# A change to a kernel

A Trainium2 kernel in Tile. Each change is traced through the code before it is run; then its result is given, and at the end why.

## The inputs

From the reference program:

~~~python
D_MODEL = 1024
BATCH = 1
SEQ = 256
DEPTH = 1
GRID_W = 64
CTX_LEN = 256
HGRN_HEADS = 4
HGRN_DK = 128
HGRN_DV = 128
HGRN_W = HGRN_HEADS * HGRN_DK
GLA_HEADS = 4
GLA_DK = 64
GLA_DV = 128
GLA_WK = GLA_HEADS * GLA_DK
GLA_WV = GLA_HEADS * GLA_DV
GLA_GATE_RANK = 16
GLA_GATE_NORMALIZER = 16.0
CHUNK = 64
IN_SIZES = (HGRN_W, HGRN_W, HGRN_W, HGRN_W, HGRN_W,
            GLA_WK, GLA_WK, GLA_WV, GLA_GATE_RANK, GLA_GATE_RANK, GLA_WV,
            D_MODEL, D_MODEL)
IN_DIM = sum(IN_SIZES)
N_EXPERTS = 32
TOP_K = 4
D_EXPERT = 1024
SWIGLU_LIMIT = 7.0
SWIGLU_ALPHA = 1.702
MOE_BLOCK = 256
NORM_EPS = 1e-6
kernel_name = "hybrid_hgrn2_gla_moe_prefix_dit"
_drawn_inputs = setup_inputs
def setup_inputs(seed: int = 0) -> dict:
    key = jax.random.key(seed)
    ks = jax.random.split(key, 27)
    nrm = lambda k, shape, s: jax.random.normal(k, shape, jnp.float32) * s
    gain = lambda k, shape: 1.0 + 0.02 * jax.random.normal(k, shape, jnp.float32)
    D, E, F = D_MODEL, N_EXPERTS, D_EXPERT
    return {
        "x": nrm(ks[0], (BATCH, SEQ, D), 1.0),
        "c": nrm(ks[1], (BATCH, D), 1.0),
        "ctx": nrm(ks[2], (BATCH, CTX_LEN, D), 1.0),
        "c_ctx": nrm(ks[3], (D,), 1.0),
        "w_ada": nrm(ks[4], (DEPTH, D, 6 * D), 0.5 * D ** -0.5),
        "b_ada": nrm(ks[5], (DEPTH, 6 * D), 0.01),
        "g_pre_mix": gain(ks[6], (DEPTH, D)),
        "g_post_mix": gain(ks[7], (DEPTH, D)),
        "g_pre_ffn": gain(ks[8], (DEPTH, D)),
        "g_post_ffn": gain(ks[9], (DEPTH, D)),
        "w_in": nrm(ks[10], (DEPTH, D, IN_DIM), D ** -0.5),
        "hgrn_lb": nrm(ks[11], (DEPTH + 1, 2, HGRN_W), 0.1),
        "hgrn_norm_w": gain(ks[12], (DEPTH, HGRN_DV)),
        "gla_gk_w2": nrm(ks[13], (DEPTH, 2, GLA_GATE_RANK, GLA_WK), GLA_GATE_RANK ** -0.5),
        "gla_gk_b": nrm(ks[14], (DEPTH, 2, GLA_WK), 0.1),
        "gla_norm_w": gain(ks[15], (DEPTH, GLA_DV)),
        "w_up_a": nrm(ks[16], (DEPTH, HGRN_W, D), HGRN_W ** -0.5),
        "w_up_b": nrm(ks[17], (DEPTH, GLA_WV, D), GLA_WV ** -0.5),
        "w_o": nrm(ks[18], (DEPTH, D, D), D ** -0.5),
        "w_router": nrm(ks[19], (DEPTH, D, E), D ** -0.5),
        "b_router": nrm(ks[20], (DEPTH, E), 0.01),
        "w_gate": nrm(ks[21], (DEPTH, E, D, F), D ** -0.5),
        "b_gate": nrm(ks[22], (DEPTH, E, F), 0.01),
        "w_up": nrm(ks[23], (DEPTH, E, D, F), D ** -0.5),
        "b_up": nrm(ks[24], (DEPTH, E, F), 0.01),
        "w_down": nrm(ks[25], (DEPTH, E, F, D), F ** -0.5),
        "b_down": nrm(ks[26], (DEPTH, E, D), 0.01),
    }
def setup_inputs(seed=0):
    import zlib
    import numpy as np
    out = dict(_drawn_inputs(seed))
    spreads = {}
    factors = {'g_post_mix': 4.354,
     'g_post_ffn': 8.0,
     'hgrn_norm_w': 7.767,
     'gla_norm_w': 4.674,
     'b_router': 2.9,
     'b_gate': 8.0,
     'b_up': 8.0,
     'b_down': 8.0}
    for name, (base, spread) in spreads.items():
        noise = np.random.default_rng([zlib.crc32(name.encode()), seed]).standard_normal(out[name].shape)
        drawn = base * np.exp(spread * noise) if base else spread * noise
        out[name] = __import__('jax').numpy.asarray(drawn.astype(out[name].dtype))
    for name, factor in factors.items():
        out[name] = (out[name] * factor).astype(out[name].dtype)
    return out
~~~

## The kernel

This version passes the check below. Parts that the changes do not touch are left out, as marked.

~~~python
from contextlib import ExitStack
import concourse.bass as bass
import concourse.tile as tile
from concourse import mybir
from concourse.masks import make_identity
from concourse._compat import with_exitstack
F32 = mybir.dt.float32
F32R = mybir.dt.float32r
I32 = mybir.dt.int32
U32 = mybir.dt.uint32
AF = mybir.ActivationFunctionType
ALU = mybir.AluOpType
AX = mybir.AxisListType
ENG = mybir.EngineType
PSUM = bass.MemoryType.PSUM
P = 128
D = 1024
KT = D // P
L = 256
T = 512
NB = T // P
EPS = 1e-6
NE = 32
SLOTS = 64
NG = 2
UNIT = 2048
RING_A = 3
RING_B = 7
RING_C = 6
C_QA, C_ZF, C_ZB, C_IA, C_OGA, C_QB, C_VB, C_R, C_OGB, C_MGA, C_MGB = (
# ... lines 31 to 40 left out
):
    nc = tc.nc
    dbg = dbg or (lambda name, ap: None)
    def bcast_row(ap, n):
        return bass.AP(tensor=ap.tensor, offset=ap.offset, ap=[[0, P], [1, n]])
    def mm(o, a, b, start, stop):
        nc.tensor.matmul(o, lhsT=a, rhs=b, start=start, stop=stop, skip_group_check=True)
    def mm3(o, a, b, start, stop):
        mm(o, a[0], b[0], start, False)
        mm(o, a[0], b[1], False, False)
        mm(o, a[1], b[0], False, stop)
    def tr(o, i, n=P):
        nc.tensor.transpose(o, i, ident[:n, :n])
    const = ctx.enter_context(tc.tile_pool(name="const", bufs=1, side="left"))
    rings = [ctx.enter_context(tc.tile_pool(name="ring_a", bufs=RING_A, side="left"))]
    slots = [0] * RING_A
    scan_ctx = ExitStack()
    scan = scan_ctx.enter_context(tc.tile_pool(name="scan", bufs=1, side="left"))
    mix_ctx = ExitStack()
    mix = mix_ctx.enter_context(tc.tile_pool(name="mix", bufs=1, side="right"))
    ps_ctx = ExitStack()
    pb = ps_ctx.enter_context(tc.tile_pool(name="pb", bufs=3, space=PSUM))
    px = ps_ctx.enter_context(tc.tile_pool(name="px", bufs=2, space=PSUM))
    psc = ps_ctx.enter_context(tc.tile_pool(name="psc", bufs=1, space=PSUM))
    po = ps_ctx.enter_context(tc.tile_pool(name="po", bufs=2, space=PSUM))
    stream = []
    loaded = {}
    at = {"load": 0, "take": 0, "done": 0, "turn": 0}
    def cols(key, w, c0, n=256):
        stream.append((key, w[:, c0:c0 + n].rearrange("(kt p) n -> p kt n", p=P)))
    def rows_(key, w, k0, n):
        stream.append((key, w[k0 * P:(k0 + n) * P, :].rearrange("(kt p) n -> p kt n", p=P)))
    def load_more():
        while at["load"] < min(at["done"] + len(slots), len(stream)):
            key, src = stream[at["load"]]
            pool = rings[slots[at["turn"] % len(slots)]]
            at["turn"] += 1
            t = pool.tile([P, UNIT], F32, name="wt")
            v = t.rearrange("p (k n) -> p k n", k=src.shape[1])
            nc.sync.dma_start(v, src)
            loaded[key] = v
            at["load"] += 1
    def grow(name, n):
        rings.append(ctx.enter_context(tc.tile_pool(name=name, bufs=n, side="left")))
        slots[:] = [len(rings) - 1] * n + slots[at["turn"] % len(slots):] + slots[:at["turn"] % len(slots)]
        at["turn"] = 0
    def take(key, hold=False):
        assert stream[at["take"]][0] == key, (stream[at["take"]][0], key)
        if not hold:
            at["done"] = at["take"]
        load_more()
        at["take"] += 1
        return loaded.pop(key)
    def both(name, w, c0):
        for h in range(2):
            cols(f"{name}{h}", w, c0 + 256 * h)
# ... lines 97 to 125 left out
        for nm, w in (("g", w_gate), ("u", w_up), ("d", w_down)):
            for k in range(4):
                rows_(f"{nm}{e}{k}", w[0, e], 2 * k, 2)
    rows = scan.tile([100, P], F32, name="rows")
# ... lines 130 to 134 left out
    x_sb = mix.tile([P, 2, D], F32, name="v_a")
    ctx_sb = mix.tile([P, 2, D], F32, name="v_b")
# ... lines 137 to 141 left out
    ident = const.tile([P, P], F32, name="ident")
    make_identity(nc, ident)
    ones = const.tile([P, P], F32, name="ones")
    nc.vector.memset(ones, 1.0)
    half = const.tile([P, 8], F32, name="half")
    nc.vector.memset(half, -0.5)
    mask_f = scan.tile([P, P], F32, name="mask_f")
    mask_b = scan.tile([P, P], F32, name="mask_b")
# ... lines 150 to 153 left out
    sel2 = const.tile([P, 2], F32, name="sel2")
# ... lines 155 to 157 left out
    rmask = scan.tile([P, T], F32, name="rmask")
    nc.vector.memset(rmask, 1.0)
    nc.vector.memset(rmask.rearrange("p (b t) -> p b t", t=P)[:, :, 0:1], 0.0)
    hmask = scan.tile([P, 2], F32, name="hmask")
    nc.vector.tensor_reduce(hmask, ident.rearrange("p (h j) -> p h j", h=2), axis=AX.X, op=ALU.add)
    pm = [scan.tile([P, 4, P], F32, name=f"pm{d}") for d in range(2)]
    for d in range(2):
        nc.gpsimd.memset(pm[d], 0.0)
    def rsqrt_mean(dst, ss, n):
        nc.vector.tensor_scalar(dst, ss, 1.0 / n, EPS, op0=ALU.mult, op1=ALU.add)
        nc.gpsimd.tensor_tensor(dst, dst, half[:, :dst.shape[1]], op=ALU.pow)
    par_ps = px.tile([P, 4, P], F32, name="px")
    tr(par_ps[:, 0, 0:100], rows, 100)
    par = const.tile([P, 100], F32, name="par")
# ... lines 172 to 174 left out
    cst = const.tile([P, KT, 32], F32, name="cst")
    nc.gpsimd.memset(cst, 0.0)
    csig = const.tile([P, 16], F32, name="csig")
# ... lines 178 to 181 left out
    xn_t = [scan.tile([P, KT // 2, T], F32, name=nm) for nm in ("lf", "cum")]
    for i in range(4):
        src = (x_sb if i < 2 else ctx_sb)[:, i % 2]
        xn = mix.tile([P, D], F32, name="xn", bufs=2)
        ss = const.tile([P, 1], F32, name="ss", bufs=4)
        nc.scalar.activation(xn, src, AF.Square, accum_out=ss)
        rs = const.tile([P, 1], F32, name="rs", bufs=4)
        rsqrt_mean(rs, ss, D)
        nc.vector.tensor_scalar(xn, src, rs, None, op0=ALU.mult)
        for g in range(2):
            pt = px.tile([P, 4, P], F32, name="px")
# ... lines 193 to 199 left out
    mod = const.tile([P, 48, 2], F32, name="mod")
    def ada_rows(j):
        ps = pb.tile([P, 512], F32, name="pb")
        for h in range(2):
            w = take(f"ada{j}{h}")
            for k in range(KT):
                g = 32 * (k % 4)
                mm(ps[g:g + 32, h * 256:(h + 1) * 256], cst[:, k, :], w[:, k, :], k < 4, k >= 4)
        ar = mix.tile([P, 512], F32, name="ar", bufs=2)
        nc.scalar.copy(ar, ps)
        return ar
    def ada_cols(j):
        ar = ada_rows(j)
        pc = px.tile([P, 4, P], F32, name="px")
        for cc in range(4):
            mm(pc[:, cc, 0:2], ar[:, cc * P:(cc + 1) * P], sel2, True, True)
        nc.vector.tensor_tensor(mod[:, 4 * j:4 * j + 4, :], pc[:, :, 0:2],
                                bada_t[:, 4 * j:4 * j + 4].unsqueeze(2).to_broadcast([P, 4, 2]), op=ALU.add)
    def ada_bcast(j, dst, gain):
        ar = ada_rows(j)
        pg = pb.tile([P, 512], F32, name="pb")
        mm(pg, sel2[:, 0:1].to_broadcast([P, P]), ar, True, True)
        s = slice(512 * (j % 2), 512 * (j % 2) + 512)
        br = mix.tile([P, 512], F32, name="ar", bufs=2)
        nc.scalar.dma_start(br, bcast_row(b_ada[0, 512 * j:512 * (j + 1)], 512))
        gr = mix.tile([P, D], F32, name="xn", bufs=2)[:, :512]
        nc.scalar.dma_start(gr, bcast_row(gain[0, s], 512))
        nc.vector.tensor_add(br, pg, br)
        nc.gpsimd.tensor_mul(dst[:, s], br, gr)
    for j in range(4):
        ada_cols(j)
    a1 = const.tile([P, KT, 2], F32, name="a1")
    nc.vector.scalar_tensor_tensor(a1, mod[:, 8:16, :], 1.0, gpre_t.unsqueeze(2).to_broadcast([P, KT, 2]),
                                   op0=ALU.add, op1=ALU.mult)
    h_hi = [mix.tile([P, KT, L], F32R, name=f"h_hi{s}") for s in range(2)]
    h_lo = [mix.tile([P, KT, L], F32R, name=f"h_lo{s}") for s in range(2)]
# ... lines 236 to 243 left out
    lmax = const.tile([P, 8], F32, name="lmax")
    nc.vector.tensor_max(lmax, lbv[:, 0], lbv[:, 1])
    lexp = const.tile([P, 2, 8], F32, name="lexp")
    nc.vector.tensor_sub(lexp, lbv, lmax.unsqueeze(1).to_broadcast([P, 2, 8]))
    nc.scalar.activation(lexp, lexp, AF.Exp)
    lsum = const.tile([P, 8], F32, name="lsum")
    nc.vector.tensor_add(lsum, lexp[:, 0], lexp[:, 1])
    nc.vector.reciprocal(lsum, lsum)
    lb = const.tile([P, 8], F32, name="lb")
    oml = const.tile([P, 8], F32, name="oml")
    nc.vector.tensor_mul(lb, lexp[:, 0], lsum)
    nc.vector.tensor_scalar(oml, lb, -1.0, 1.0, op0=ALU.mult, op1=ALU.add)
    def split(src):
        kk, n = src.shape[1:]
        pairs = []
        for k0 in range(0, kk, kk // 2):
            hi, lo = (mix.tile([P, kk // 2, n], F32R, name=nm, bufs=3) for nm in ("whi", "wlo"))
            s = src[:, k0:k0 + kk // 2]
            nc.scalar.copy(hi, s)
            nc.vector.tensor_sub(lo, s, hi.bitcast(F32))
            pairs += [(hi[:, k], lo[:, k]) for k in range(kk // 2)]
        return pairs
    def proj_t(key, both_streams, evac):
        w = split(take(key))
        n = 2 if both_streams else 1
        for m in range(2):
            ps = pb.tile([P, 512], F32, name="pb")
            c_ = slice(m * P, (m + 1) * P)
            for s in range(n):
                for k in range(KT):
                    mm3(ps[:, s * L:(s + 1) * L], (w[k][0][:, c_], w[k][1][:, c_]), (h_hi[s][:, k], h_lo[s][:, k]),
                        k == 0, k == KT - 1)
            evac(m, ps[:, :n * L])
    def proj_m(key, ntok, evac):
        w = split(take(key))
        for t in range(ntok):
            ps = pb.tile([P, 512], F32, name="pb")
            o = ps[:, :256]
            s = slice((t % 2) * P, (t % 2 + 1) * P)
            for k in range(KT):
                mm3(o, (h_hi[t // 2][:, k, s], h_lo[t // 2][:, k, s]), w[k], k == 0, k == KT - 1)
            evac(t, o)
    def decays(d, lf, n, kt, kk, q_t, esc, kscale):
        cum = scan.tile([P, 4, T], F32, name="cum")
# ... lines 288 to 296 left out
        tot = scan.tile([P, 4, NB], F32, name="tot")[:, :n]
        ref = scan.tile([P, 4, NB], F32, name="ref")[:, :n]
        wx = scan.tile([P, 3, n], F32, name="wx")
# ... lines 300 to 307 left out
        else:
            nc.vector.tensor_add(tot, cb[:, :, :, P - 1], lfb[:, :, :, P - 1])
            nc.vector.tensor_copy(ref[:, :, 0:2], cb[:, :, 0:2, P // 2])
            nc.vector.memset(ref[:, :, 2], 0.0)
            nc.vector.tensor_scalar(ref[:, :, 3], tot[:, :, 2], -1.0, None, op0=ALU.mult)
            nc.vector.tensor_sub(wx[:, 0], tot[:, :, 1], ref[:, :, 1])
            nc.vector.tensor_sub(wx[:, 2], tot[:, :, 0], ref[:, :, 0])
            nc.vector.tensor_add(wx[:, 1], wx[:, 2], tot[:, :, 1])
            nc.vector.tensor_add(wx[:, 2], wx[:, 2], ref[:, :, 1])
        rb = ref.unsqueeze(3).to_broadcast([P, n, NB, P])
        for g in range(n):
            if d == 0:
                nc.vector.tensor_tensor(cb[:, g], rb[:, g], cb[:, g], op=ALU.subtract)
            else:
                nc.vector.tensor_tensor(cb[:, g], cb[:, g], rb[:, g], op=ALU.subtract)
        qt = scan.tile([P, n, L], F32, name=f"qt{n}{d}")
        nc.scalar.activation(lf[:, :n], cum[:, :n], AF.Exp, scale=esc)
        nc.scalar.activation(qt, cum[:, :n, 0:L], AF.Exp, scale=-esc)
        ws = scan.tile([P, 3, 4], F32, name=f"ws{n}{d}")
        if n == 4:
            nc.scalar.activation(ws, wx, AF.Exp, scale=esc)
        else:
            nc.scalar.activation(wx, wx, AF.Exp, scale=esc)
            for hh in range(2):
                nc.vector.tensor_scalar(ws[:, :, hh::2], wx, hmask[:, hh:hh + 1], None, op0=ALU.mult)
        for g in range(n):
            if kscale is None:
                nc.vector.tensor_mul(kt[:, g], kk[:, g], lf[:, g])
            else:
                nc.vector.scalar_tensor_tensor(kt[:, g], kk[:, g], kscale[:, g:g + 1], lf[:, g],
                                               op0=ALU.mult, op1=ALU.mult)
        nc.vector.tensor_mul(qt, qt, q_t)
        return kt, qt, ws
    q_a = scan.tile([P, 4, L], F32, name="q_a")
    for h in range(2):
        proj_t(f"qa{h}", False, lambda m, o: nc.scalar.copy(q_a[:, 2 * h + m], o))
    br_a = []
    for d in range(2):
        sp = scan.tile([P, 4, T], F32, name=f"sp{d}")
        lf = scan.tile([P, 4, T], F32, name="lf")
        def evac_z(m, o):
            nc.scalar.activation(sp[:, 2 * h + m], o, AF.Sigmoid, scale=-1.0)
            nc.scalar.activation(lf[:, 2 * h + m], o, AF.Sigmoid)
        for h in range(2):
            proj_t(f"z{'fb'[d]}{h}", True, evac_z)
        for g in range(4):
            i = 4 * d + g
            nc.scalar.activation(lf[:, g], lf[:, g], AF.Ln, scale=oml[:, i:i + 1], bias=lb[:, i:i + 1])
        br_a.append(decays(d, lf, 4, sp, sp, q_a, 1.0, oml[:, 4 * d:4 * d + 4]))
    v_a = mix.tile([P, NB, 512], F32, name="v_a")
    for h in range(2):
        proj_m(f"ia{h}", NB, lambda t, o: nc.scalar.copy(v_a[:, t, h * 256:(h + 1) * 256], o))
    def states(br, n, v):
        gw = 4 // n
        res = []
        for d in range(2):
            kt, _, ws = br[d]
            first, second = (0, 1) if d == 0 else (1, 0)
            def keys_t(b):
                pt = px.tile([P, 4, P], F32, name="px")
                for g in range(n):
                    tr(pt[:, g], kt[:, g, b * P:(b + 1) * P])
                ks = scan.tile([P, 4, P], F32, name="ks", bufs=2)
                nc.scalar.copy(ks[:, :n], pt[:, :n])
                return ks
            def outer(blocks):
                kss = [keys_t(b) for b in blocks]
                p_ = px.tile([P, 4, P], F32, name="px")
                for g in range(n):
                    for i, b in enumerate(blocks):
                        mm(p_[:, g * gw:(g + 1) * gw, :], kss[i][:, g],
                           v[:, b, g * gw * P:(g + 1) * gw * P], i == 0, i == len(blocks) - 1)
                return p_
            def wb(i):
                return ws[:, i].unsqueeze(2).to_broadcast([P, 4, P])
            sc_ = outer((2, 3))
            s1 = scan.tile([P, 4, P], F32, name=f"s1{d}")
            s2 = scan.tile([P, 4, P], F32, name=f"s2{d}")
            nc.vector.tensor_tensor(s1, sc_, wb(0), op=ALU.mult)
            nc.vector.tensor_tensor(s2, sc_, wb(1), op=ALU.mult)
            xl = outer((first,))
            t_ = scan.tile([P, 4, P], F32, name="ks", bufs=2)
            nc.vector.tensor_tensor(t_, xl, wb(2), op=ALU.mult)
            nc.gpsimd.tensor_tensor(s2, s2, t_, op=ALU.add)
            res.append({first: s1, second: s2})
        return res
    def outputs(br, n, v, st, b, q_rhs):
        gw = 4 // n
        o = po.tile([P, 4, P], F32, name="po")
        ts_ = slice(b * P, (b + 1) * P)
        for d in range(2):
            kt, qt, _ = br[d]
            sc_ = psc.tile([P, 4, P], F32, name="psc")
            for g in range(n):
                mm(sc_[:, g * gw:(g + 1) * gw, :], kt[:, g, ts_], q_rhs(d, g, ts_), True, True)
            nc.vector.copy_predicated(
                pm[d], (mask_f, mask_b)[d].bitcast(I32).unsqueeze(1).to_broadcast([P, 4, P]), sc_)
            for g in range(n):
                mm(o[:, g * gw:(g + 1) * gw, :], qt[:, g, ts_], st[d][b][:, g * gw:(g + 1) * gw, :],
                   d == 0 and g == 0, False)
            for h in range(4):
                mm(o[:, h], pm[d][:, h], v[:, b, h * P:(h + 1) * P], False, d == 1 and h == 3)
        return o
    def gates(nm, nw):
        g_ = mix.tile([P, 2, 512], F32, name="og")
        nwb = scan.tile([P, P], F32, name="nw", bufs=2)
        nc.scalar.dma_start(nwb, bcast_row(nw[0], P))
        for h in range(2):
            def evac(t, o):
                s = g_[:, t, h * 256:(h + 1) * 256]
                nc.scalar.activation(s, o, AF.Sigmoid)
                nc.vector.tensor_mul(s, s, o)
                s = s.rearrange("p (h v) -> p h v", v=P)
                nc.gpsimd.tensor_tensor(s, s, nwb.unsqueeze(1).to_broadcast([P, 2, P]), op=ALU.mult)
            proj_m(f"{nm}{h}", 2, evac)
        return g_
    def readout(hl, o, b, gate):
        sq = scan.tile([P, 4, P], F32, name="ks", bufs=2)
        nc.scalar.activation(sq, o, AF.Square)
        ss = scan.tile([P, 4], F32, name="ss4", bufs=2)
        nc.vector.tensor_reduce(ss, sq, axis=AX.X, op=ALU.add)
        rs = scan.tile([P, 4], F32, name="rs4", bufs=2)
        rsqrt_mean(rs, ss, P)
        y = scan.tile([P, 4, P], F32, name="ks", bufs=2)
        nc.vector.tensor_tensor(y, o, rs.unsqueeze(2).to_broadcast([P, 4, P]), op=ALU.mult)
        nc.vector.tensor_tensor(y, y, gate[:, b].rearrange("p (h v) -> p h v", v=P), op=ALU.mult)
        pt = px.tile([P, 4, P], F32, name="px")
        for h in range(4):
            tr(pt[:, h], y[:, h])
        sl = slice(b * P, (b + 1) * P)
        nc.scalar.copy(hl[:, 0, :, sl], pt)
        nc.vector.tensor_sub(hl[:, 1, :, sl], pt, hl[:, 0, :, sl].bitcast(F32))
    st_a = states(br_a, 4, v_a)
    ada_cols(6)
    q_b = scan.tile([P, 2, L], F32, name="q_b")
    k_b = scan.tile([P, 2, T], F32, name="k_b")
    proj_t("qkb0", False, lambda m, o: nc.scalar.activation(q_b[:, m], o, AF.Copy, scale=0.125))
    proj_t("qkb1", True, lambda m, o: nc.scalar.copy(k_b[:, m], o))
    w_r = mix.tile([P, D], F32, name="xn", bufs=2).rearrange("p (k n) -> p k n", k=KT)
    nc.scalar.dma_start(w_r, w_in[0, :, C_R:C_R + P].rearrange("(kt p) n -> p kt n", p=P))
    w2 = mix.tile([32, 512], F32, name="ar", bufs=2).rearrange("p (d n) -> p d n", d=2)
# ... lines 449 to 452 left out
    ps = pb.tile([P, 512], F32, name="pb")
    for s in range(2):
        for k in range(KT):
            mm3(ps[:, s * L:(s + 1) * L], w[k], (h_hi[s][:, k], h_lo[s][:, k]),
                k == 0, k == KT - 1)
    r_t = scan.tile([32, T], F32, name="r_t")
    nc.scalar.copy(r_t, ps[0:32, :])
    ada_cols(7)
    br_b = []
    for d in range(2):
        al = scan.tile([P, 4, T], F32, name="lf")
        ab = scan.tile([P, 4, T], F32, name="cum")
        for g in range(2):
            ps = pb.tile([P, 512], F32, name="pb")
            mm(ps, w2[:, d, g * P:(g + 1) * P], r_t, True, True)
            nc.vector.tensor_scalar(al[:, g], ps, gkb_t[:, 2 * d + g:2 * d + g + 1], None, op0=ALU.add)
        nc.scalar.activation(ab[:, :2], al[:, :2], AF.Abs)
        nc.scalar.activation(ab[:, :2], ab[:, :2], AF.Exp, scale=-1.0)
        nc.scalar.activation(ab[:, :2], ab[:, :2], AF.Ln, bias=1.0)
        nc.vector.scalar_tensor_tensor(al[:, :2], al[:, :2], 0.0, ab[:, :2], op0=ALU.min, op1=ALU.subtract)
        kt2 = scan.tile([P, 2, T], F32, name=f"kt2{d}")
        br_b.append(decays(d, al, 2, kt2, k_b, q_b, 1.0 / 16.0, None))
    v_b = mix.tile([P, NB, 512], F32, name="v_b")
    for h in range(2):
        proj_m(f"vb{h}", NB, lambda t, o: nc.scalar.copy(v_b[:, t, h * 256:(h + 1) * 256], o))
    qbd = []
    for d in range(2):
        z = scan.tile([P, 2, 2, L], F32, name=("q_a", "qbd1")[d])
        nc.gpsimd.memset(z, 0.0)
        for hh in range(2):
            pr_ = slice(64 * hh, 64 * hh + 64)
            nc.gpsimd.tensor_copy(z[pr_, :, hh, :], br_b[d][1][pr_])
        qbd.append(z)
    ada_cols(8)
    og = gates("oga", hgrn_norm_w)
    y_a = mix.tile([P, 2, 4, L], F32R, name="h_hi1")
    for b in range(2):
        o = outputs(br_a, 4, v_a, st_a, b, lambda d, g, t: br_a[d][1][:, g, t])
        readout(y_a, o, b, og)
    ada_cols(9)
    st_b = states(br_b, 2, v_b)
    og = gates("ogb", gla_norm_w)
    y_b = mix.tile([P, 2, 4, L], F32R, name="h_lo1")
    for b in range(2):
        o = outputs(br_b, 2, v_b, st_b, b, lambda d, g, t: qbd[d][:, g, :, t])
        readout(y_b, o, b, og)
    scan_ctx.close()
    late = ctx.enter_context(tc.tile_pool(name="late", bufs=1, side="left"))
    grow("ring_b", RING_B)
    def merge_gate(dst, nm):
        n = int(nm[-1])
        for h in range(2):
            c0 = n * 512 + h * 256
            proj_m(f"{nm}{h}", 2, lambda t, o: nc.scalar.activation(dst[:, t, c0:c0 + 256], o, AF.Sigmoid))
    mga = mix.tile([P, 2, D], F32, name="v_a")
    mgb = mix.tile([P, 2, D], F32, name="v_b")
    gt1 = late.tile([P, D], F32, name="gt1")
    gt2 = late.tile([P, D], F32, name="gt2")
    x1 = late.tile([P, 2, D], F32, name="x1")
# ... lines 512 to 520 left out
    for i, (mg, y) in enumerate(((mga, y_a), (mgb, y_b))):
        for n in range(2):
            w = split(take(f"up{'ab'[i]}{n}"))
            for t in range(2):
                ps = pb.tile([P, 512], F32, name="pb")
                s = slice(t * P, (t + 1) * P)
                for k in range(4):
                    mm3(ps, (y[:, 0, k, s], y[:, 1, k, s]), w[k], k == 0, k == 3)
                s = slice(n * 512, (n + 1) * 512)
                nc.vector.tensor_mul(mg[:, t, s], mg[:, t, s], ps)
                if i:
                    nc.gpsimd.tensor_tensor(mga[:, t, s], mga[:, t, s], mg[:, t, s], op=ALU.add)
        if i == 0:
            ada_bcast(11, gt2, g_post_ffn)
    m_hi = mix.tile([P, KT, L], F32R, name="h_hi0")
    m_lo = mix.tile([P, KT, L], F32R, name="h_lo0")
    for t in range(2):
        for g in range(2):
            pt = px.tile([P, 4, P], F32, name="px")
            for k in range(4):
                tr(pt[:, k], mga[:, t, (4 * g + k) * P:(4 * g + k + 1) * P])
            sl = (slice(None), slice(4 * g, 4 * g + 4), slice(t * P, (t + 1) * P))
            nc.scalar.copy(m_hi[sl], pt)
            nc.vector.tensor_sub(m_lo[sl], pt, m_hi[sl].bitcast(F32))
    mo = mix.tile([P, 2, D], F32, name="v_b")
    mss = late.tile([P, 2, 4], F32, name="mss")
    for n in range(4):
        w = split(take(f"wo{n}"))
        for t in range(2):
            ps = pb.tile([P, 512], F32, name="pb")
            o = ps[:, :256]
            s = slice(t * P, (t + 1) * P)
            for k in range(KT):
                mm3(o, (m_hi[:, k, s], m_lo[:, k, s]), w[k], k == 0, k == KT - 1)
            sq = mix.tile([P, 512], F32, name="ar", bufs=2)
            nc.scalar.activation(sq[:, :256], o, AF.Square, accum_out=mss[:, t, n:n + 1])
            nc.vector.tensor_mul(mo[:, t, n * 256:(n + 1) * 256], o, gt1[:, n * 256:(n + 1) * 256])
    xn2 = late.tile([P, 2, D], F32, name="xn2")
    for t in range(2):
        ss = const.tile([P, 1], F32, name="ss", bufs=4)
        nc.vector.tensor_reduce(ss, mss[:, t], axis=AX.X, op=ALU.add)
        rs = const.tile([P, 1], F32, name="rs", bufs=4)
        rsqrt_mean(rs, ss, D)
        nc.vector.scalar_tensor_tensor(x1[:, t], mo[:, t], rs, x1[:, t], op0=ALU.mult, op1=ALU.add)
        ss2 = const.tile([P, 1], F32, name="ss", bufs=4)
        nc.scalar.activation(xn2[:, t], x1[:, t], AF.Square, accum_out=ss2)
        rs2 = const.tile([P, 1], F32, name="rs", bufs=4)
        rsqrt_mean(rs2, ss2, D)
        nc.vector.tensor_scalar(xn2[:, t], x1[:, t], rs2, None, op0=ALU.mult)
    dbg("x1", x1)
    before = mix.tile([P, P], F32, name="before")
    nc.gpsimd.affine_select(out=before, in_=ones, pattern=[[1, P]], compare_op=ALU.is_ge, fill=0.0,
                            base=-1, channel_multiplier=-1)
    a2 = late.tile([P, KT], F32, name="a2")
    nc.vector.scalar_tensor_tensor(a2, mod[:, 32:40, 0], 1.0, gffn_t, op0=ALU.add, op1=ALU.mult)
    sh2 = mod[:, 24:32, 0]
    wr = late.tile([P, KT, NE], F32, name="wr")
    nc.scalar.dma_start(wr, w_router[0].rearrange("(kt p) e -> p kt e", p=P))
    brt = mix.tile([P, NE], F32, name="brt")
    nc.scalar.dma_start(brt, bcast_row(b_router[0], NE))
    bias_t = []
    for nm, bsrc in (("bg", b_gate), ("bu", b_up)):
        bt = late.tile([P, 256], F32, name=nm)
        brow = mix.tile([P, 2, P], F32, name="ar", bufs=2)
        nc.scalar.dma_start(brow, bsrc[0].rearrange("e (r n) -> (e r) n", n=P).rearrange("(a p) n -> p a n", p=P))
        pt = px.tile([P, 4, P], F32, name="px")
        for a in range(2):
            tr(pt[:, a], brow[:, a])
        nc.vector.tensor_copy(bt, pt[:, 0:2].rearrange("p a n -> p (a n)"))
        bias_t.append(bt.rearrange("p (e h c) -> p e c h", h=2, c=4))
    h2_t = mix.tile([P, KT, L], F32, name="h_hi0")
    for t in range(2):
        for g in range(2):
            pt = px.tile([P, 4, P], F32, name="px")
            for k in range(4):
                kk = 4 * g + k
                tr(pt[:, k], xn2[:, t, kk * P:(kk + 1) * P])
            for k in range(4):
                kk = 4 * g + k
                if g:
                    nc.scalar.activation(h2_t[:, kk, t * P:(t + 1) * P], pt[:, k], AF.Identity,
                                         scale=a2[:, kk:kk + 1], bias=sh2[:, kk:kk + 1])
                else:
                    nc.vector.tensor_scalar(h2_t[:, kk, t * P:(t + 1) * P], pt[:, k], a2[:, kk:kk + 1],
                                            sh2[:, kk:kk + 1], op0=ALU.mult, op1=ALU.add)
    lg = mix.tile([P, 2, NE], F32, name="lg")
    for t in range(2):
        pl = psc.tile([P, 4, P], F32, name="psc")
        for k in range(KT):
            mm(pl[:, 0, :NE], h2_t[:, k, t * P:(t + 1) * P], wr[:, k], k == 0, k == KT - 1)
        nc.vector.tensor_add(lg[:, t], pl[:, 0, :NE], brt)
    dbg("lg", lg)
    iota_e = mix.tile([P, NE], F32, name="iota_e")
    nc.gpsimd.iota(iota_e, pattern=[[1, NE]], base=0, channel_multiplier=0,
                   allow_small_or_imprecise_dtypes=True)
    top = mix.tile([P, 2, 8], F32, name="top")
    idx = mix.tile([P, 2, 8], U32, name="idx")
    for t in range(2):
        nc.vector.max(top[:, t], lg[:, t])
        nc.vector.max_index(idx[:, t], top[:, t], lg[:, t])
    idf = mix.tile([P, 2, 4], F32, name="idf")
    nc.vector.tensor_copy(idf, idx[:, :, 0:4])
    pr = mix.tile([P, 2, 4], F32, name="pr")
    psum_ = mix.tile([P, 2], F32, name="psum_")
    nc.vector.tensor_tensor(pr, top[:, :, 0:4], top[:, :, 0:1].to_broadcast([P, 2, 4]), op=ALU.subtract)
    nc.scalar.activation(pr, pr, AF.Exp)
    nc.vector.tensor_reduce(psum_, pr, axis=AX.X, op=ALU.add)
    nc.vector.reciprocal(psum_, psum_)
    nc.vector.tensor_tensor(pr, pr, psum_.unsqueeze(2).to_broadcast([P, 2, 4]), op=ALU.mult)
    hit = mix.tile([P, 8, NE], F32, name="hit")
    nc.vector.tensor_tensor(hit, iota_e.unsqueeze(1).to_broadcast([P, 8, NE]),
                            idf.rearrange("p t k -> p (t k)").unsqueeze(2).to_broadcast([P, 8, NE]),
                            op=ALU.is_equal)
    sel = mix.tile([P, 2, NE], F32, name="sel")
    nc.vector.tensor_reduce(sel, hit.rearrange("p (t k) e -> p t e k", k=4), axis=AX.X, op=ALU.add)
    nc.vector.tensor_tensor(hit, hit, pr.rearrange("p t k -> p (t k)").unsqueeze(2).to_broadcast([P, 8, NE]),
                            op=ALU.mult)
    wgt = late.tile([P, 2, NE], F32, name="wgt")
    nc.vector.tensor_reduce(wgt, hit.rearrange("p (t k) e -> p t e k", k=4), axis=AX.X, op=ALU.add)
    pp = psc.tile([P, 4, P], F32, name="psc")
    mm(pp[:, 0, :NE], before, sel[:, 0], True, True)
    mm(pp[:, 1, :NE], ones, sel[:, 0], True, False)
    mm(pp[:, 1, :NE], before, sel[:, 1], False, True)
    mm(pp[:, 2, :NE], ones, sel[:, 0], True, False)
    mm(pp[:, 2, :NE], ones, sel[:, 1], False, True)
    pos = late.tile([P, 2, NE], F32, name="pos")
    nc.vector.scalar_tensor_tensor(pos, pp[:, 0:2, :NE], 1000.0, sel, op0=ALU.add, op1=ALU.mult)
    nc.vector.tensor_scalar(pos, pos, -1000.0, None, op0=ALU.add)
    more = late.tile([1, NE], I32, name="more")
    more_f = late.tile([1, 2, NE], F32, name="more_f")
    for i in range(2):
        nc.vector.tensor_scalar(more_f[:, i], pp[0:1, 2, :NE], float(SLOTS * (i + 1)), None, op0=ALU.is_gt)
    nc.vector.tensor_add(more, more_f[:, 0], more_f[:, 1])
    dbg("wgt", wgt)
# ... lines 655 to 658 left out
    moe = ctx.enter_context(tc.tile_pool(name="moe", bufs=1, side="right"))
    grow("ring_c", RING_C)
    qg = ctx.enter_context(tc.tile_pool(name="qg", bufs=1, space=PSUM))
    qt_ = ctx.enter_context(tc.tile_pool(name="qt_", bufs=2, space=PSUM))
    qx = ctx.enter_context(tc.tile_pool(name="qx", bufs=1, space=PSUM))
    qc = ctx.enter_context(tc.tile_pool(name="qc", bufs=2, space=PSUM))
    iota_s = late.tile([P, SLOTS], F32, name="iota_s")
    nc.gpsimd.iota(iota_s, pattern=[[1, SLOTS]], base=0, channel_multiplier=0,
                   allow_small_or_imprecise_dtypes=True)
    acc = moe.tile([P, 2, D], F32, name="acc")
    def gather(e0, n, off, tag):
        s = moe.tile([P, 2, n, SLOTS], F32, name="oh" + tag, bufs=2)
        for t in range(2):
            src = pos[:, t, e0:e0 + n]
            if off:
                sh = moe.tile([P, n], F32, name="shp" + tag, bufs=2)
                nc.vector.tensor_scalar(sh, src, float(-off), None, op0=ALU.add)
                src = sh
            nc.vector.tensor_tensor(s[:, t], iota_s.unsqueeze(1).to_broadcast([P, n, SLOTS]),
                                    src.unsqueeze(2).to_broadcast([P, n, SLOTS]), op=ALU.is_equal)
        xt = moe.tile([P, KT, n, SLOTS], F32, name="xt" + tag, bufs=1 if tag else 2)
        w_ = n * SLOTS
        per = 512 // (NG * SLOTS)
        for k2 in range(KT // per):
            pg = qx.tile([P, per, NG * SLOTS], F32, name="qx")
            for j in range(per):
                k = per * k2 + j
                for t in range(2):
                    mm(pg[:, j, :w_], xn2[:, t, k * P:(k + 1) * P],
                       s[:, t].rearrange("p e s -> p (e s)"), t == 0, t == 1)
            for j in range(per):
                k = per * k2 + j
                nc.scalar.activation(xt[:, k].rearrange("p e s -> p (e s)"), pg[:, j, :w_],
                                     AF.Identity, scale=a2[:, k:k + 1], bias=sh2[:, k:k + 1])
        return s, xt
    def expert(e, s, xt, wts):
        pw = moe.tile([P, 2, 2, SLOTS], F32, name="pw", bufs=2)
        for t in range(2):
            nc.vector.tensor_scalar(pw[:, t], s[:, t].unsqueeze(1).to_broadcast([P, 2, SLOTS]),
                                    wgt[:, t, e:e + 1], None, op0=ALU.mult)
        gu = []
        for i, nm in enumerate(("g", "u")):
            ps = qg.tile([P, 512], F32, name="q" + nm)
            for k in range(KT):
                w = wts(f"{nm}{e}{k // 2}")
                for h in range(2):
                    mm(ps[64 * h:64 * h + 64, :], xt[:, k], w[:, k % 2, h * 512:(h + 1) * 512],
                       k == 0, k == KT - 1)
            sb = moe.tile([P, 512], F32, name="gus", bufs=2)
            nc.scalar.copy(sb, ps)
            pt = qt_.tile([P, 4, 2, SLOTS], F32, name="qt_")
            for cc in range(4):
                tr(pt[:, cc].rearrange("p h s -> p (h s)"), sb[:, cc * P:(cc + 1) * P])
            r = moe.tile([P, 4, 2, SLOTS], F32, name="r" + nm, bufs=2)
            nc.vector.tensor_tensor(r, pt, bias_t[i][:, e].unsqueeze(3).to_broadcast([P, 4, 2, SLOTS]),
                                    op=ALU.add)
            gu.append(r)
        g, u = (a.rearrange("p c h s -> p (c h s)") for a in gu)
        nc.vector.tensor_scalar(g, g, 7.0, None, op0=ALU.min)
        nc.vector.tensor_scalar(u, u, 7.0, -7.0, op0=ALU.min, op1=ALU.max)
        sg = moe.tile([P, 512], F32, name="sg")
        nc.scalar.activation(sg, g, AF.Sigmoid, scale=1.702)
        nc.vector.tensor_mul(g, g, sg)
        nc.vector.scalar_tensor_tensor(u, u, 1.0, g, op0=ALU.add, op1=ALU.mult)
        act = gu[1]
        pt = qt_.tile([P, 4, 2, SLOTS], F32, name="qt_")
        ptv = pt.rearrange("p c h s -> p (c h s)")
        for t in range(2):
            tr(ptv[:, t * P:(t + 1) * P], pw[:, t].rearrange("p h s -> p (h s)"))
        pws = moe.tile([P, 2, P], F32, name="pws", bufs=2)
        nc.scalar.copy(pws.rearrange("p t n -> p (t n)"), ptv[:, 0:256])
        py = qx.tile([P, 512], F32, name="qy")
        for k in range(KT):
            w = wts(f"d{e}{k // 2}")
            for h in range(2):
                mm(py[64 * h:64 * h + 64, :], act[:, k % 4, k // 4], w[:, k % 2, h * 512:(h + 1) * 512],
                   k == 0, k == KT - 1)
        y = moe.tile([P, 512], F32, name="y", bufs=2)
        nc.scalar.copy(y, py)
        for t in range(2):
            for h in range(2):
                hp = slice(64 * h, 64 * h + 64)
                pc = qc.tile([P, 512], F32, name="qc")
                mm(pc, pws[hp, t], y[hp, :], True, True)
                sl = acc[:, t, h * 512:(h + 1) * 512]
                nc.vector.tensor_tensor(sl, pc, sl, op=ALU.add)
    def overflow(e, wts):
        v = {en: nc.values_load(more[0:1, e:e + 1], engines=(en,), min_val=0, max_val=2,
                                skip_runtime_bounds_check_because="a sum of two comparisons")
             for en in (ENG.PE, ENG.Activation, ENG.DVE)}
        for arm in tc.Switch(v, 3):
            for i in range((0, 1, 3)[arm]):
                s, xt = gather(e, 1, SLOTS * (i + 1), "o")
                expert(e, s[:, :, 0], xt[:, :, 0], wts)
    s4, xt4 = gather(0, NG, 0, "")
    bd = moe.tile([NE, D], F32, name="xt", bufs=2)
    nc.scalar.dma_start(bd, b_down[0])
    wt_ps = qx.tile([P, 512], F32, name="qx")
    for t in range(2):
        tr(wt_ps[:NE, t * P:(t + 1) * P], wgt[:, t])
    wt_t = moe.tile([NE, 2, P], F32, name="wt_t")
    nc.vector.tensor_copy(wt_t, wt_ps[:NE, 0:256].rearrange("p (t n) -> p t n", t=2))
    for t in range(2):
        for h in range(2):
            pc = qc.tile([P, 512], F32, name="qc")
            mm(pc, wt_t[:, t], bd[:, h * 512:(h + 1) * 512], True, True)
            nc.vector.tensor_copy(acc[:, t, h * 512:(h + 1) * 512], pc)
    for e in range(NE):
        if e and e % NG == 0:
            s4, xt4 = gather(e, NG, 0, "")
        at["done"] = at["take"]
        have = {}
        def wts(key):
            if key not in have:
                have[key] = take(key, hold=True)
            return have[key]
        expert(e, s4[:, :, e % NG], xt4[:, :, e % NG], wts)
        overflow(e, wts)
    dbg("acc", acc)
    for t in range(2):
        res = moe.tile([P, D], F32, name="xt", bufs=2)
        ss = const.tile([P, 1], F32, name="ss", bufs=4)
        nc.scalar.activation(res, acc[:, t], AF.Square, accum_out=ss)
        rs = const.tile([P, 1], F32, name="rs", bufs=4)
        rsqrt_mean(rs, ss, D)
        nc.vector.tensor_mul(acc[:, t], acc[:, t], gt2)
        nc.vector.scalar_tensor_tensor(res, acc[:, t], rs, x1[:, t], op0=ALU.mult, op1=ALU.add)
        nc.sync.dma_start(out[0, t * P:(t + 1) * P, :], res)
_INS = ["x", "c", "ctx", "c_ctx", "w_ada", "b_ada", "g_pre_mix", "g_post_mix", "g_pre_ffn", "g_post_ffn",
        "w_in", "hgrn_lb", "hgrn_norm_w", "gla_gk_w2", "gla_gk_b", "gla_norm_w", "w_up_a", "w_up_b", "w_o",
        "w_router", "b_router", "w_gate", "b_gate", "w_up", "b_up", "w_down", "b_down"]
def kernel(**inputs):
# ... lines 791 to 797 left out
    for name in _INS:
        a = _np.ascontiguousarray(inputs[name])
        arrays[f"in_{name}_dram"] = a
        args.append(nc.dram_tensor(f"in_{name}_dram", a.shape, _mybir.dt.from_np(a.dtype),
                                   kind="ExternalInput").ap())
    args.append(nc.dram_tensor("out_0_dram", (1, 256, 1024), _mybir.dt.float32, kind="ExternalOutput").ap())
    with _tile.TileContext(nc) as tc:
        kernel_body(tc, *args)
    r = _run(nc, [arrays], core_ids=[0])
    return r.results[0]["out_0_dram"]
~~~

## The check

Each version is built for the chip and then run in the instruction-level simulator with its race detector on. The run must end, and the outputs must be finite and agree with the reference within bounds. A version can fail by a data race, a semaphore race, a deadlock, NaN or inf, wrong values, a read of memory that it has not written, or a refusal by the build. The simulator fills memory that was never written with NaN and refuses most reads of bytes that still belong to an earlier tile. Tile gives a tile its slot at its first write; tiles of one tag take their slots in the order in which the code first writes them, while other ready work may be reordered; a deadlock over slots is found when the kernel is built.

## Change 1, to the kernel above

~~~diff
--- before.py
+++ after.py
@@ -666,8 +666,8 @@
     nc.gpsimd.iota(iota_s, pattern=[[1, SLOTS]], base=0, channel_multiplier=0,
                    allow_small_or_imprecise_dtypes=True)
     acc = moe.tile([P, 2, D], F32, name="acc")
-    def gather(e0, n, off, tag):
-        s = moe.tile([P, 2, n, SLOTS], F32, name="oh" + tag, bufs=2)
+    def one_hot(e0, n, off, tag):
+        s = moe.tile([P, 2, n, SLOTS], F32, name="oh" + tag, bufs=1 if tag else 2)
         for t in range(2):
             src = pos[:, t, e0:e0 + n]
             if off:
@@ -676,65 +676,73 @@
                 src = sh
             nc.vector.tensor_tensor(s[:, t], iota_s.unsqueeze(1).to_broadcast([P, n, SLOTS]),
                                     src.unsqueeze(2).to_broadcast([P, n, SLOTS]), op=ALU.is_equal)
-        xt = moe.tile([P, KT, n, SLOTS], F32, name="xt" + tag, bufs=1 if tag else 2)
-        w_ = n * SLOTS
-        per = 512 // (NG * SLOTS)
-        for k2 in range(KT // per):
-            pg = qx.tile([P, per, NG * SLOTS], F32, name="qx")
-            for j in range(per):
-                k = per * k2 + j
-                for t in range(2):
-                    mm(pg[:, j, :w_], xn2[:, t, k * P:(k + 1) * P],
-                       s[:, t].rearrange("p e s -> p (e s)"), t == 0, t == 1)
-            for j in range(per):
-                k = per * k2 + j
-                nc.scalar.activation(xt[:, k].rearrange("p e s -> p (e s)"), pg[:, j, :w_],
-                                     AF.Identity, scale=a2[:, k:k + 1], bias=sh2[:, k:k + 1])
-        return s, xt
-    def expert(e, s, xt, wts):
+        return s
+    def gather(xt, s, r):
+        w_ = xt.shape[2] * SLOTS
+        pg = qx.tile([P, 4, NG * SLOTS], F32, name="qx")
+        for j in range(4):
+            k = 4 * r + j
+            for t in range(2):
+                mm(pg[:, j, :w_], xn2[:, t, k * P:(k + 1) * P], s[:, t].rearrange("p e s -> p (e s)"),
+                   t == 0, t == 1)
+        for j in range(4):
+            k = 4 * r + j
+            nc.scalar.activation(xt[:, k].rearrange("p e s -> p (e s)"), pg[:, j, :w_],
+                                 AF.Identity, scale=a2[:, k:k + 1], bias=sh2[:, k:k + 1])
+    def half_products(ps, x_, w, k0):
+        for k in range(2):
+            for h in range(2):
+                mm(ps[64 * h:64 * h + 64, :], x_(k0 + k), w[:, k, h * 512:(h + 1) * 512],
+                   k0 + k == 0, k0 + k == KT - 1)
+    def turned(sb, i, e):
+        pt = qt_.tile([P, 4, 2, SLOTS], F32, name="qt_")
+        for cc in range(4):
+            tr(pt[:, cc].rearrange("p h s -> p (h s)"), sb[:, cc * P:(cc + 1) * P])
+        r = moe.tile([P, 4, 2, SLOTS], F32, name="rg" if i == 0 else "ru", bufs=2)
+        nc.vector.tensor_tensor(r, pt, bias_t[i][:, e].unsqueeze(3).to_broadcast([P, 4, 2, SLOTS]), op=ALU.add)
+        return r, r.rearrange("p c h s -> p (c h s)")
+    def expert(e, s, xt, wts, tag="", fill=(), before_d=()):
         pw = moe.tile([P, 2, 2, SLOTS], F32, name="pw", bufs=2)
         for t in range(2):
             nc.vector.tensor_scalar(pw[:, t], s[:, t].unsqueeze(1).to_broadcast([P, 2, SLOTS]),
                                     wgt[:, t, e:e + 1], None, op0=ALU.mult)
-        gu = []
-        for i, nm in enumerate(("g", "u")):
-            ps = qg.tile([P, 512], F32, name="q" + nm)
-            for k in range(KT):
-                w = wts(f"{nm}{e}{k // 2}")
-                for h in range(2):
-                    mm(ps[64 * h:64 * h + 64, :], xt[:, k], w[:, k % 2, h * 512:(h + 1) * 512],
-                       k == 0, k == KT - 1)
-            sb = moe.tile([P, 512], F32, name="gus", bufs=2)
-            nc.scalar.copy(sb, ps)
-            pt = qt_.tile([P, 4, 2, SLOTS], F32, name="qt_")
-            for cc in range(4):
-                tr(pt[:, cc].rearrange("p h s -> p (h s)"), sb[:, cc * P:(cc + 1) * P])
-            r = moe.tile([P, 4, 2, SLOTS], F32, name="r" + nm, bufs=2)
-            nc.vector.tensor_tensor(r, pt, bias_t[i][:, e].unsqueeze(3).to_broadcast([P, 4, 2, SLOTS]),
-                                    op=ALU.add)
-            gu.append(r)
-        g, u = (a.rearrange("p c h s -> p (c h s)") for a in gu)
-        nc.vector.tensor_scalar(g, g, 7.0, None, op0=ALU.min)
-        nc.vector.tensor_scalar(u, u, 7.0, -7.0, op0=ALU.min, op1=ALU.max)
-        sg = moe.tile([P, 512], F32, name="sg")
-        nc.scalar.activation(sg, g, AF.Sigmoid, scale=1.702)
-        nc.vector.tensor_mul(g, g, sg)
-        nc.vector.scalar_tensor_tensor(u, u, 1.0, g, op0=ALU.add, op1=ALU.mult)
-        act = gu[1]
+        pg = qg.tile([P, 512], F32, name="qg")
+        for j in range(4):
+            half_products(pg, lambda k: xt[:, k], wts(f"g{e}{j}"), 2 * j)
+            if j == 1:
+                for f in fill:
+                    f()
+        gs = moe.tile([P, 512], F32, name="gus", bufs=2)
+        nc.scalar.copy(gs, pg)
+        pu = qg.tile([P, 512], F32, name="qu")
+        for j in range(4):
+            half_products(pu, lambda k: xt[:, k], wts(f"u{e}{j}"), 2 * j)
+            if j == 1:
+                _, g = turned(gs, 0, e)
+                nc.vector.tensor_scalar(g, g, 7.0, None, op0=ALU.min)
+                sg = moe.tile([P, 512], F32, name="sg")
+                nc.scalar.activation(sg, g, AF.Sigmoid, scale=1.702)
+                nc.vector.tensor_mul(g, g, sg)
+        us = moe.tile([P, 512], F32, name="gus", bufs=2)
+        nc.scalar.copy(us, pu)
         pt = qt_.tile([P, 4, 2, SLOTS], F32, name="qt_")
         ptv = pt.rearrange("p c h s -> p (c h s)")
         for t in range(2):
             tr(ptv[:, t * P:(t + 1) * P], pw[:, t].rearrange("p h s -> p (h s)"))
-        pws = moe.tile([P, 2, P], F32, name="pws", bufs=2)
+        pws = moe.tile([P, 2, P], F32, name="pws" + tag)
         nc.scalar.copy(pws.rearrange("p t n -> p (t n)"), ptv[:, 0:256])
+        act, u = turned(us, 1, e)
+        nc.vector.tensor_scalar(u, u, 7.0, -7.0, op0=ALU.min, op1=ALU.max)
+        nc.vector.scalar_tensor_tensor(u, u, 1.0, g, op0=ALU.add, op1=ALU.mult)
+        for f in before_d:
+            f()
         py = qx.tile([P, 512], F32, name="qy")
-        for k in range(KT):
-            w = wts(f"d{e}{k // 2}")
-            for h in range(2):
-                mm(py[64 * h:64 * h + 64, :], act[:, k % 4, k // 4], w[:, k % 2, h * 512:(h + 1) * 512],
-                   k == 0, k == KT - 1)
-        y = moe.tile([P, 512], F32, name="y", bufs=2)
+        for j in range(4):
+            half_products(py, lambda k: act[:, k % 4, k // 4], wts(f"d{e}{j}"), 2 * j)
+        y = moe.tile([P, 512], F32, name="y" + tag)
         nc.scalar.copy(y, py)
+        return y, pws
+    def scatter(y, pws):
         for t in range(2):
             for h in range(2):
                 hp = slice(64 * h, 64 * h + 64)
@@ -748,9 +756,16 @@
              for en in (ENG.PE, ENG.Activation, ENG.DVE)}
         for arm in tc.Switch(v, 3):
             for i in range((0, 1, 3)[arm]):
-                s, xt = gather(e, 1, SLOTS * (i + 1), "o")
-                expert(e, s[:, :, 0], xt[:, :, 0], wts)
-    s4, xt4 = gather(0, NG, 0, "")
+                s = one_hot(e, 1, SLOTS * (i + 1), "o")
+                xt = moe.tile([P, KT, 1, SLOTS], F32, name="xto")
+                for r in range(2):
+                    gather(xt, s, r)
+                scatter(*expert(e, s[:, :, 0], xt[:, :, 0], wts, "o"))
+    def new_group(e):
+        return one_hot(e, NG, 0, ""), moe.tile([P, KT, NG, SLOTS], F32, name="xt", bufs=2)
+    s4, xt4 = new_group(0)
+    for r in range(2):
+        gather(xt4, s4, r)
     bd = moe.tile([NE, D], F32, name="xt", bufs=2)
     nc.scalar.dma_start(bd, b_down[0])
     wt_ps = qx.tile([P, 512], F32, name="qx")
@@ -758,22 +773,34 @@
         tr(wt_ps[:NE, t * P:(t + 1) * P], wgt[:, t])
     wt_t = moe.tile([NE, 2, P], F32, name="wt_t")
     nc.vector.tensor_copy(wt_t, wt_ps[:NE, 0:256].rearrange("p (t n) -> p t n", t=2))
-    for t in range(2):
-        for h in range(2):
-            pc = qc.tile([P, 512], F32, name="qc")
-            mm(pc, wt_t[:, t], bd[:, h * 512:(h + 1) * 512], True, True)
-            nc.vector.tensor_copy(acc[:, t, h * 512:(h + 1) * 512], pc)
+    def start_acc():
+        for t in range(2):
+            for h in range(2):
+                pc = qc.tile([P, 512], F32, name="qc")
+                mm(pc, wt_t[:, t], bd[:, h * 512:(h + 1) * 512], True, True)
+                nc.vector.tensor_copy(acc[:, t, h * 512:(h + 1) * 512], pc)
+    pending = start_acc
     for e in range(NE):
-        if e and e % NG == 0:
-            s4, xt4 = gather(e, NG, 0, "")
         at["done"] = at["take"]
         have = {}
         def wts(key):
             if key not in have:
                 have[key] = take(key, hold=True)
             return have[key]
-        expert(e, s4[:, :, e % NG], xt4[:, :, e % NG], wts)
+        i = e % NG
+        if i == 0 and e + NG < NE:
+            ahead = []
+            def first():
+                ahead.extend(new_group(e + NG))
+                gather(ahead[1], ahead[0], 0)
+            nxt = [first, lambda: gather(ahead[1], ahead[0], 1)]
+        done = expert(e, s4[:, :, i], xt4[:, :, i], wts, fill=(pending,),
+                      before_d=(nxt[i],) if e + NG - i < NE else ())
         overflow(e, wts)
+        pending = (lambda d: lambda: scatter(*d))(done)
+        if i == NG - 1 and e + 1 < NE:
+            s4, xt4 = ahead
+    pending()
     dbg("acc", acc)
     for t in range(2):
         res = moe.tile([P, D], F32, name="xt", bufs=2)
~~~

### Trace

1. The diff, hunk by hunk.
 - `gather` is split: `one_hot` makes tag "oh"/"oho" (2 buffers / 1) and "shpo"; `gather(xt, s, r)` fills half `r` of `xt` through tag "qx".
 - `half_products` and `turned` are factored out. `expert` interleaves: `fill` runs after the second g weight piece, the g transpose after the second u piece, `before_d` ahead of the d products. Tags "pws" and "y" go from 2 buffers to 1, and gain "pwso" and "yo".
 - `scatter` (qc banks, `acc`) becomes a separate call.
 - `overflow` calls `one_hot`, `gather` twice, `expert` with "o", and `scatter` at once.
 - `new_group(0)` and both gathers precede `bd`; the start of `acc` becomes `start_acc`.
 - The loop prefetches the next group and defers each scatter as `pending`.

2. Gather arithmetic. The old `per` was 512 // (2*64) = 4, and KT // per = 2 rounds. The new one uses `k = 4 * r + j`: r=0 gives k 0..3, r=1 gives 4..7. `w_ = xt.shape[2] * SLOTS` is 128 for a group and 64 for "xto". `pg` is 4*128*4 = 2048 bytes, one bank. Each j finishes t=0 and t=1 before the next j's start clears the bank's bits, so no open sum is overwritten. All eight k are written for group 0, and for later groups if both halves run (step 6).

3. Weight indices and takes. `half_products(pg, ..., wts(f"g{e}{j}"), 2 * j)` covers k = 2j and 2j+1 with `w[:, k]` for k 0,1, which equals the old `k // 2`, `k % 2`. Start is at 0 and stop at 7. The takes run g0..g3, u0..u3, d0..d3, matching the stream. `at["done"] = at["take"]` gives 12e; loads reach 12e+16, whose slots belonged to tiles below 12e. Neither `fill` nor `before_d` takes a weight, and the overflow arms find all 12 keys in `have`. The stream assertion cannot fire from the interleaving.

4. Does interleaving break an open PSUM group? In the g group, `fill` issues matmuls into "qc" banks. In the u group, `turned(gs, 0, e)` transposes into "qt_". Tags qg, qu, qt_ x2, qx, qy, qc x2 total 8 banks, all distinct. The Trainium skill's PSUM page says a `first_mm` clears bits only in the bank and quadrants of its own output. So the partial sums in qg and qu keep their bits. The two h halves sit on partitions 0..63 and 64..127, separate quadrants, and their starts do not meet. `before_d` writes "qx" before `py` in "qy" starts, again another bank.

5. Does a single buffer for "y" and "pws" deadlock or lose data? Expert 0 writes y and pws, and `pending` holds them. Expert 1 calls `pending` at j == 1 of the g products, before its own `pws` and `y` writes. All four scatter matmuls therefore stand earlier in program order than the next first write, and that write waits only on older PE reads. Expert 0's overflow between them uses "yo" and "pwso", so it does not need the held slots. Within arm 2, trips i=0,1,2 each scatter before the next trip writes "yo"; "oho" and "xto" likewise have all readers earlier. The final pair is read by `pending()` after the loop.

6. Closures and prefetch. e=0: i=0, 2 < 32, `ahead = []`; `before_d` runs `first`, with e still 0, so `new_group(2)` and half 0. e=1: `nxt[1]` does half 1 on the same list; then `s4, xt4 = ahead`. e=2 uses it and prefetches group 4. e=28 prefetches 30, e=29 finishes it and swaps. e=30: e + NG - i = 32, so no fill; e=31 also gives 32. No stale call occurs, and each xt has eight written rows before expert use. `(lambda d: lambda: scatter(*d))(done)` binds its tuple at once, so late binding is closed too.

7. Tag "xt", 2 buffers. Order of first writes: group 0, `bd`, group 2's tile at e=0. Group 0 is still needed by expert 1, so does the third tile wait on it? Its ACT write would then stand ahead of expert 1's ACT work and nothing could proceed. The last readers of `bd` are the `start_acc` matmuls, run by `fill` in expert 0's g products, before `before_d`. One slot is thus free when the third tile is written. Slots are described as allocated from a free pool at first write, so bd's slot serves. If instead slots were bound in strict rotation, this would be a deadlock; that is the residual risk.
 Later, at e=2, group 2 is live, while group 0's last reads, expert 1's u products, are already issued, so its slot comes free. At e=28 the same holds. The `res` tiles come after all readers.

8. Tag "oh", 2 buffers: group 0 and group 2 take both. The third write is at e=2, when group 0's last reader (`pw` in expert 1) has been issued. Closed.

9. `acc` order. Who writes it first? `start_acc` in expert 0's fill, with `nc.vector.tensor_copy` over all four 512-column pieces. Overflow 0 then adds, and the scatter of expert 0 adds in expert 1. Nothing reads `acc` before that copy. `wt_t` is written before the loop. The final `acc[:, t]` reads follow `pending()`. Only fp32 addition order changes.

10. Other short-lived tags. "qt_": the g transpose, the pw transpose, the u transpose; each is drained by the DVE or ACT instruction written right after it, so two slots suffice. "gus": gs is read by the four transposes before `us` and before the next expert. "sg" is read at once. `rg` stays live from the u half to the product with u; the following "rg" is in the next expert. `turned` returns both `r` and its flat view, and `act` is `r`, updated in place through `u`, so the down products read the activated value. Its `bias_t[i]` index is 0 for g and 1 for u.

11. Operands and space. Matmul and transpose outputs are PSUM, copies out run on ACT or DVE, and no GpSimd touches PSUM. Space: pws 2 x 1 KiB becomes 1+1, y 2 x 2 KiB becomes 1+1, and "oho" loses 512 bytes. No growth.

12. Tiles live across `tc.Switch`: y, pws, ahead's `s` and `xt`. They are written before the block and read or completed after it, as separate tags from those used inside ("oho", "xto", "yo", "pwso"). Shared tags "pw", "gus", "rg", "ru", "sg" have no reader pending across the block, since `scatter` needs only y and pws. The arms therefore find their slots free.

13. Weighing. No certain fault was found. The riskiest new access is the write of the prefetched "xt" tile at e=0 while group 0 is live; the line that closes it is `fill=(pending,)` with `start_acc`, which spends `bd` before `before_d`. The forecast is a pass, with a slot deadlock as the main alternative.

Verdict before the run: it passes the check (chance of passing: 84 in 100).

### Result

The version passed the check.

## Why change 1 passed

A near version deadlocked:

~~~text
DeadlockException: Deadlock detected!
Tile wt_4499 (needed by I-4500, InstDMACopy from kernel.py::80) is waiting for a slot of tag 'wt' (without tag= or offset=, a tile's tag is its name) of pool 'ring_b' (bufs=7); all of that tag's slots are held by wt_3180, wt_3219, wt_3229, wt_3249, wt_3289, wt_3559, wt_3849.
Tile pws_4060 (needed by I-3970, BassTileSwitchBlock from kernel.py::757) is waiting for a slot of tag 'pws' (without tag= or offset=, a tile's tag is its name) of pool 'moe' (bufs=2); only 1 of that tag's slots is held (by pws_3914), but this control-flow block can't start until as many are free as its body uses.
[cut]
~~~

From that version to this one:

~~~diff
--- before.py
+++ after.py
@@ -702,5 +702,5 @@
         nc.vector.tensor_tensor(r, pt, bias_t[i][:, e].unsqueeze(3).to_broadcast([P, 4, 2, SLOTS]), op=ALU.add)
         return r, r.rearrange("p c h s -> p (c h s)")
-    def expert(e, s, xt, wts, fill=(), before_u=(), before_d=()):
+    def expert(e, s, xt, wts, tag="", fill=(), before_d=()):
         pw = moe.tile([P, 2, 2, SLOTS], F32, name="pw", bufs=2)
         for t in range(2):
@@ -730,5 +730,5 @@
         for t in range(2):
             tr(ptv[:, t * P:(t + 1) * P], pw[:, t].rearrange("p h s -> p (h s)"))
-        pws = moe.tile([P, 2, P], F32, name="pws", bufs=2)
+        pws = moe.tile([P, 2, P], F32, name="pws" + tag)
         nc.scalar.copy(pws.rearrange("p t n -> p (t n)"), ptv[:, 0:256])
         act, u = turned(us, 1, e)
@@ -740,5 +740,5 @@
         for j in range(4):
             half_products(py, lambda k: act[:, k % 4, k // 4], wts(f"d{e}{j}"), 2 * j)
-        y = moe.tile([P, 512], F32, name="y", bufs=2)
+        y = moe.tile([P, 512], F32, name="y" + tag)
         nc.scalar.copy(y, py)
         return y, pws
@@ -761,5 +761,5 @@
                 for r in range(2):
                     gather(xt, s, r)
-                scatter(*expert(e, s[:, :, 0], xt[:, :, 0], wts))
+                scatter(*expert(e, s[:, :, 0], xt[:, :, 0], wts, "o"))
     def new_group(e):
         return one_hot(e, NG, 0, ""), moe.tile([P, KT, NG, SLOTS], F32, name="xt", bufs=2)
~~~

The easiest place to break is the deferred scatter. `pending = (lambda d: lambda: scatter(*d))(done)` keeps an expert's `y` and `pws` alive past `overflow(e, wts)`, since their readers are written only in the next expert's `fill`, or for the last expert in the `pending()` after the loop.

The near version gave the overflow arms the same two-slot tag `pws`. Its message says one slot was held by pws_3914, and that the BassTileSwitchBlock needing pws_4060 "can't start until as many are free as its body uses". That rule comes from the message, not from a skill page. Arm 2 makes three trips, so the body likely wants both slots. The held tile's reader, likely the deferred scatter, stands after the block, so neither can move. The wait for `wt` in ring_b is likely a consequence: the arms read weight tiles through `have`, so the last readers of those tiles are in that block or behind it.

Here `name="pws" + tag` and `name="y" + tag`, with `wts, "o")` in the overflow call, give the arms `pwso` and `yo`. Inside an arm `scatter(*expert(...))` empties them each trip. The one `pws` and `y` slot of the main path is emptied by `for f in fill: f()` before the next expert writes them. The printed message does not name `y`; its likely deadlock alone is not run. The prefetched `xt` and `oh` tiles also cross the block, but no arm uses those tags.

On a chip. No chip run of this version is shown, and a pass in the simulator leaves that open.

The trace in hindsight. The forecast was right. Step 5 decided it, with step 12: the overflow "uses "yo" and "pwso", so it does not need the held slots", and the tiles left pending lie outside the arms' tags. Step 13 ranked the prefetched `xt` tile as riskiest, while the near run shows the held `pws` was the nearer danger.

Step 3 is false in "gives 12e": `at["take"]` also counts every weight taken before the experts, so the value is that earlier count plus 12e. The ring argument holds with the offset.

Step 6 is false in "so no fill": at e=30 and e=31 it is `before_d` that is empty, while `fill=(pending,)` still runs the deferred scatter. Step 12's list of tiles live across the block is short: at even e the current `s4` and `xt4` are also read by the next expert, and weight tiles cross too. No arm allocates from the tags "oh", "xt" or "wt", so its conclusion stands.

Step 7 left a doubt about slots bound "in strict rotation". Rotation would give group 2's tile group 0's slot while expert 1 still needs it, so the successful build settles that a free slot serves.

To carry over. When a change defers a tile's last read past a `tc.Switch`, check whether the arms allocate from the same tag: the block needs the slots its body uses free before it starts, and a tile whose last read has to stay behind the block cannot free one.
